# A change to a kernel

A Trainium2 kernel in Tile for eight cores. Each change is traced through the code before it is run; then its result is given, and at the end why.

## The inputs

From the reference program:

~~~python
D_MODEL = 1024
BATCH = 1
SEQ = 512
DEPTH = 1
CHUNK = 64
Q_BLOCK = 128
FOX_HEADS = D_MODEL // 128
FOX_HD = 64
FOX_W = FOX_HEADS * FOX_HD
ML_HEADS = 4
ML_HD = D_MODEL // 8
ML_W = ML_HEADS * ML_HD
CONV_K = 4
N_MEM = 256
X_HEADS = 4
X_HD = D_MODEL // X_HEADS
D_FF = 4 * D_MODEL
N_BRANCH = 2
EPS = 1e-6
SPLIT_SIZES = (FOX_W, FOX_W, FOX_W, FOX_HEADS,
               2 * ML_W, ML_W, ML_W, ML_HEADS, ML_HEADS,
               N_BRANCH * D_MODEL)
IN_WIDTH = sum(SPLIT_SIZES)
SPLIT_POINTS = tuple(int(s) for s in np.cumsum(SPLIT_SIZES)[:-1])
kernel_name = "hybrid_fox_mlstm_gated_trunk"
_drawn_inputs = setup_float32
def setup_float32(seed: int = 0) -> dict:
    key = jax.random.key(0)
    ks = jax.random.split(key, 32)
    f32 = jnp.float32
    def nrm(k, shape, fan_in):
        return jax.random.normal(k, shape, f32) * (fan_in ** -0.5)
    def gain(k, shape):
        return 1.0 + 0.02 * jax.random.normal(k, shape, f32)
    return {
        "x": jax.random.normal(ks[0], (BATCH, SEQ, D_MODEL), f32),
        "mem": jax.random.normal(ks[1], (BATCH, N_MEM, D_MODEL), f32),
        "norm_mix": gain(ks[2], (DEPTH, D_MODEL)),
        "norm_xattn": gain(ks[3], (DEPTH, D_MODEL)),
        "norm_mem": gain(ks[4], (DEPTH, D_MODEL)),
        "norm_mlp": gain(ks[5], (DEPTH, D_MODEL)),
        "w_in": nrm(ks[6], (DEPTH, D_MODEL, IN_WIDTH), D_MODEL),
        "b_fox_f": jax.random.uniform(ks[7], (DEPTH, FOX_HEADS), f32, 2.0, 5.0),
        "b_mlstm_i": 0.1 * jax.random.normal(ks[8], (DEPTH, ML_HEADS), f32),
        "b_mlstm_f": jax.random.uniform(ks[9], (DEPTH, ML_HEADS), f32, 3.0, 6.0),
        "b_gate": 0.01 * jax.random.normal(ks[10], (DEPTH, N_BRANCH * D_MODEL), f32),
        "conv_w": nrm(ks[11], (DEPTH, CONV_K, 2 * ML_W), CONV_K),
        "conv_b": 0.01 * jax.random.normal(ks[12], (DEPTH, 2 * ML_W), f32),
        "mlstm_norm": gain(ks[13], (DEPTH, ML_W)),
        "w_up_fox": nrm(ks[14], (DEPTH, FOX_W, D_MODEL), FOX_W),
        "w_up_mlstm": nrm(ks[15], (DEPTH, ML_W, D_MODEL), ML_W),
        "w_mix_out": nrm(ks[16], (DEPTH, D_MODEL, D_MODEL), D_MODEL),
        "w_xq": nrm(ks[17], (DEPTH, D_MODEL, D_MODEL), D_MODEL),
        "w_xkv": nrm(ks[18], (DEPTH, D_MODEL, 2 * D_MODEL), D_MODEL),
        "w_xo": nrm(ks[19], (DEPTH, D_MODEL, D_MODEL), D_MODEL),
        "w_mlp_in": nrm(ks[20], (DEPTH, D_MODEL, D_FF), D_MODEL),
        "w_mlp_out": nrm(ks[21], (DEPTH, D_FF, D_MODEL), D_FF),
        "norm_final": gain(ks[22], (D_MODEL,)),
    }
def setup_float32(seed=0):
    import zlib
    import numpy as np
    out = dict(_drawn_inputs(seed))
    spreads = {}
    factors = {'norm_mix': 4.647,
     'norm_xattn': 8.0,
     'norm_mem': 8.0,
     'norm_mlp': 9.179,
     'b_mlstm_i': 64.0,
     'b_gate': 8.0,
     'conv_b': 24.327,
     'mlstm_norm': 8.0,
     'norm_final': 22.46}
    for name, (base, spread) in spreads.items():
        noise = np.random.default_rng([zlib.crc32(name.encode()), seed]).standard_normal(out[name].shape)
        drawn = base * np.exp(spread * noise) if base else spread * noise
        out[name] = __import__('jax').numpy.asarray(drawn.astype(out[name].dtype))
    for name, factor in factors.items():
        out[name] = (out[name] * factor).astype(out[name].dtype)
    return out
def setup_inputs():
    return {k: jnp.asarray(v).astype(jnp.bfloat16) for k, v in setup_float32(0).items()}
~~~

## The kernel

This version passes the check below. Parts that the changes do not touch are left out, as marked.

~~~python
from concourse import mybir
import concourse.bass as bass
from concourse.replica_groups import get_cc_xor_peer_info
BF = mybir.dt.bfloat16
F16 = mybir.dt.float16
F32 = mybir.dt.float32
AF = mybir.ActivationFunctionType
ALU = mybir.AluOpType
AX = mybir.AxisListType
G8 = [list(range(8))]
ALL = ("core_a", "core_b", "hbm")
def input_shard_spec():
    return {
        "b_fox_f": (None, ALL),
        "b_mlstm_i": (None, ("core_a", "core_b")),
        "b_mlstm_f": (None, ("core_a", "core_b")),
        "b_gate": (None, ALL),
        "mlstm_norm": (None, ALL),
        "w_mlp_in": (None, None, ("core_b", "hbm")),
        "w_mlp_out": (None, ("core_b", "hbm"), None),
        "w_xq": (None, "hbm", ("core_a", "core_b")),
        "w_xo": (None, ("core_a", "core_b"), "hbm"),
    }
def kernel(tc, ins, outs):
# ... lines 25 to 30 left out
    with ExitStack() as es:
        cst = es.enter_context(tc.tile_pool(name="cst", bufs=1))
        big = es.enter_context(tc.tile_pool(name="big", bufs=1))
        wk = es.enter_context(tc.tile_pool(name="wk", bufs=2))
        ps = es.enter_context(tc.tile_pool(name="ps", bufs=1, space=bass.MemoryType.PSUM))
        def pt_(shape, dt, name, tag, bufs):
            return ps.tile(list(shape), dt, name=name, tag=tag, bufs=bufs)
        def pj(shape=(128, 512), dt=F32, name="pj"):
            return pt_(shape, dt, name, "pj", 2)
        def at(shape=(128, 512), dt=F32, name="at"):
            return pt_(shape, dt, name, "at", 2)
        def tp(shape, dt, name="tp"):
            return pt_(shape, dt, name, "tp", 2)
        def sm(shape, dt=F32, name="sm"):
            return pt_(shape, dt, name, "sm", 1)
        def nm(shape=(128, 512), dt=F32, name="nm"):
            return pt_(shape, dt, name, "nm", 1)
        nc.scalar.preload_act_table_set("natural_log_exp_and_others")
        def POW(ap, n):
            nc.gpsimd.tensor_tensor(out=ap, in0=ap, in1=nhalf[:, 0:n], op=ALU.pow)
        xt = [big.tile([128, 1024], BF, name=f"x{j}") for j in range(4)]
        pra = cst.tile([8, 128], BF, name="pra")
        for j in range(4):
            nc.sync.dma_start(out=xt[j][:], in_=x[j * 128:(j + 1) * 128, :])
            if j == 0:
                nc.sync.dma_start(out=pra[:], in_=ins["norm_mix"][0].rearrange("(k p) -> k p", p=128))
        pid = nc.sync.partition_id()
        head = pid // 2
        wqk = big.tile([128, 8, 128], BF, name="wqk")
        wm = big.tile([128, 8, 128], BF, name="wm")
        NV = 3 + 64 + 128 + 64
        wv = big.tile([128, 8, NV], BF, name="wv", tag="wv")
        wg = big.tile([128, 8, 256], BF, name="wg", tag="wg")
        def win(dst, off, n):
            nc.sync.dma_start(out=dst, in_=w_in[:, :, bass.ds(off, n)])
        win(wv[:, :, 0:1], 1536 + pid, 1)
        win(wv[:, :, 1:2], 3596 + head, 1)
        win(wv[:, :, 2:3], 3592 + head, 1)
        win(wv[:, :, 3:67], 1024 + pid * 64, 64)
        win(wv[:, :, 67:195], 2568 + head * 128, 128)
        win(wv[:, :, 195:259], 3080 + pid * 64, 64)
        prb = cst.tile([48, 128], BF, name="prb")
        for i, n in enumerate(["norm_xattn", "norm_mem", "norm_mlp"]):
            nc.sync.dma_start(out=prb[i * 8:(i + 1) * 8, :], in_=ins[n][0].rearrange("(k p) -> k p", p=128))
        nc.sync.dma_start(out=prb[24:32, :], in_=ins["norm_final"][:].rearrange("(k p) -> k p", p=128))
        nc.sync.dma_start(out=prb[32:34, :], in_=ins["b_gate"][0].rearrange("(k p) -> k p", p=128))
        mt = [big.tile([128, 1024], BF, name=f"m{j}") for j in range(2)]
        for j in range(2):
            nc.sync.dma_start(out=mt[j][:], in_=mem[j * 128:(j + 1) * 128, :])
        win(wm[:], 1544 + (pid % 2) * 512 + head * 128, 128)
        win(wqk[:, :, 0:64], pid * 64, 64)
        win(wqk[:, :, 64:128], 512 + pid * 64, 64)
        def const(shape, dt, val, name, eng=None):
            t = cst.tile(shape, dt, name=name)
            (eng or nc.gpsimd).memset(t[:], val)
            return t
        def ident(dt, name):
            t = const([128, 128], dt, 0.0, name)
            nc.gpsimd.affine_select(out=t[:], in_=t[:], compare_op=ALU.not_equal, fill=1.0, base=0, pattern=[[-1, 128]], channel_multiplier=1)
            return t
        id16 = ident(F16, "id16")
        idb = ident(BF, "idb")
        prc = cst.tile([4, 128], BF, name="prc")
# ... lines 94 to 98 left out
        def zero_bank(t):
            nc.tensor.matmul(t[:], lhsT=zrow[:, 0:128], rhs=zrow[:], start=True, stop=False, skip_group_check=True)
# ... lines 101 to 108 left out
        gb = cst.tile([128, 3], BF, name="gb")
# ... lines 110 to 114 left out
        cb = cst.tile([1, 128], BF, name="cb")
# ... lines 116 to 119 left out
        nc.gpsimd.affine_select(out=pmask[:], in_=pmask[:], compare_op=ALU.is_ge, fill=1e4, base=0, pattern=[[1, 128]], channel_multiplier=-1)
        idf = ident(F32, "idf")
        zero_f = const([128, 1], F32, 0.0, "zero_f")
        gn = cst.tile([128, 64], BF, name="gn")
        gnh = cst.tile([128, 64], F32, name="gnh")
        nc.gpsimd.dma_start(out=gn[:], in_=ins["mlstm_norm"][:, :].to_broadcast([128, 64]))
        qT = big.tile([128, 512], F16, name="qT")
        kT = big.tile([128, 512], F16, name="kT")
# ... lines 128 to 130 left out
        vml = big.tile([128, 4, 129], F16, name="vml")
        nc.gpsimd.memset(vml[:, :, 128:129], 1.0)
        wxkv = big.tile([128, 2, 8, 256], BF, name="wxkv")
        wxk, wxv = wxkv[:, 0], wxkv[:, 1]
        wxq = big.tile([128, 4, 256], BF, name="wxq")
        wxo = big.tile([128, 2, 512], BF, name="wxo")
        xkv = ins["w_xkv"][0].rearrange("(k p) n -> p k n", p=128)
        nc.sync.dma_start(out=wxk, in_=xkv[:, :, bass.ds(head * 256, 256)])
        nc.sync.dma_start(out=wxq[:], in_=ins["w_xq"][0].rearrange("(k p) n -> p k n", p=128))
        win(wg[:], 3600 + pid * 256, 256)
        nc.sync.dma_start(out=wxv, in_=xkv[:, :, bass.ds(1024 + head * 256, 256)])
        nc.sync.dma_start(out=wxo[:], in_=ins["w_xo"][0].rearrange("(k p) n -> p k n", p=128))
        xo_n = big.tile([64, 1024], BF, name="xo_n")
        nc.sync.dma_start(out=xo_n[:], in_=x[bass.ds(pid * 64, 64), :])
        wup = big.tile([128, 8, 1024], BF, name="wup")
        wmix = big.tile([128, 8, 1024], BF, name="wmix")
        w1v = ins["w_mlp_in"][0].rearrange("(k p) n -> p k n", p=128)
        w2v = ins["w_mlp_out"][0].rearrange("(k p) n -> p k n", p=128)
        w1 = [big.tile([128, 8, 256], BF, name=f"w1c{c}") for c in range(4)]
        def load_w1(c):
            nc.sync.dma_start(out=w1[c][:], in_=w1v[:, :, c * 256:(c + 1) * 256])
        par = cst.tile([128, 16], F32, name="par")
        g_mix = par[:, 0:8]
        apid = nc.scalar.partition_id()
        aown = (apid % 2) * 64
        awarm = cst.tile([1, 64], BF, name="awarm")
        dg = cst.tile([128, 4, 128], F16, name="dg")
        xT = big.tile([128, 8, 512], F16, name="xT")
        ssq = cst.tile([128, 4], F32, name="ssq")
        vfx = big.tile([128, 4, 64], F16, name="vfx")
        zn = big.tile([128, 2, 4], F32, name="zn")
        src = big.tile([128, 2, 4], F32, name="src")
        ig = big.tile([128, 2, 4], F32, name="ig")
        nc.vector.memset(ig[:, 0, :], 0.0)
        mo = big.tile([128, 4, 64], F32, name="mo")
        mog = big.tile([128, 4, 64], F32, name="mog")
        ab = big.tile([128, 2, 4], F32, name="ab")
        pab = cst.tile([128, 48], F32, name="pab")
        hbg = cst.tile([128, 2], F32, name="hbg")
        order = ExitStack()
        order.enter_context(tc.manual_schedule(engines={mybir.EngineType.Pool, mybir.EngineType.SP}))
        headsec = ExitStack()
        headsec.enter_context(tc.manual_schedule(engines={mybir.EngineType.PE, mybir.EngineType.Activation, mybir.EngineType.DVE}))
        rr = [wk.tile([128, 1], F32, name="rr", tag="rrx", bufs=4) for _ in range(4)]
        xr = [None] * 4
        xps = [None] * 4
        def sq_(j):
            if j != 1:
                jk = wk.tile([128, 1024], BF, name="jk", tag="jka", bufs=1)
                nc.scalar.activation(out=jk[:], in_=xt[j][:], func=AF.Square, accum_out=ssq[:, j:j + 1])
            else:
                jk = wk.tile([128, 1024], BF, name="jk", tag="jkv", bufs=1)
                nc.vector.scalar_tensor_tensor(out=jk[:], in0=xt[j][:], scalar=1.0, in1=xt[j][:], op0=ALU.mult, op1=ALU.mult, accum_out=ssq[:, j:j + 1])
        def rr_(j):
            nc.scalar.activation(out=rr[j][:], in_=ssq[:, j:j + 1], func=AF.Ln, scale=1.0 / 1024, bias=eps[:])
            nc.scalar.activation(out=rr[j][:], in_=rr[j][:], func=AF.Exp, scale=-0.5)
        def xr_(j):
            xr[j] = wk.tile([128, 1024], F16, name="xr", tag="xr")
            nc.vector.tensor_scalar(out=xr[j][:], in0=xt[j][:], scalar1=rr[j][:], scalar2=None, op0=ALU.mult)
        def xp_(j):
            xps[j] = tp([128, 8, 128], F16, "xtp") if j % 2 == 0 else at([128, 8, 128], F16, "xtp")
            for k in range(8):
                nc.tensor.transpose(xps[j][:, k, :], xr[j][:, k * 128:(k + 1) * 128], id16[:])
        def xT_(j):
            nc.vector.tensor_tensor(out=xT[:, 0:5, j * 128:(j + 1) * 128], in0=xps[j][:, 0:5, :], in1=g_mix[:, 0:5].unsqueeze(2).to_broadcast([128, 5, 128]), op=ALU.mult)
            for k in range(5, 8):
                nc.scalar.activation(out=xT[:, k, j * 128:(j + 1) * 128], in_=xps[j][:, k, :], func=AF.Copy, scale=g_mix[:, k:k + 1])
        nc.scalar.copy(out=awarm[:], in_=onesr[:, bass.ds(aown + 67, 64)])
        nc.scalar.copy(out=awarm[:], in_=onesr[:, bass.ds(131 - aown, 64)])
# ... lines 200 to 202 left out
        sq_(2)
        prt = pj([128, 8], BF, "prt")
        nc.tensor.transpose(prt[:], pra[:], idb[0:8, 0:8])
        xr_(0)
# ... lines 207 to 219 left out
        xp_(3)
        prt = pj([128, 4], BF, "prtc")
        nc.tensor.transpose(prt[:], prc[:], idb[0:4, 0:4])
        xT_(2)
        xT_(3)
        nc.vector.tensor_copy(out=par[:, 8:12], in_=prt[:])
        for i in range(4):
            nc.vector.tensor_scalar(out=dg[:, i, :], in0=id16[:], scalar1=par[:, 8 + i:9 + i], scalar2=None, op0=ALU.mult)
        nc.vector.tensor_scalar(out=gnh[:], in0=gn[:], scalar1=0.5, scalar2=None, op0=ALU.mult)
        pvs = []
        for j in range(4):
            p = (pj if j % 2 == 0 else at)((128, NV), name="pv")
            for k in range(8):
                nc.tensor.matmul(p[:], lhsT=xT[:, k, j * 128:(j + 1) * 128], rhs=wv[:, k, :], start=(k == 0), stop=(k == 7))
            pvs.append(p)
        def evac(j):
            p = pvs[j]
            nc.scalar.copy(out=vfx[:, j, :], in_=p[:, 3:67])
            nc.scalar.copy(out=vml[:, j, 0:64], in_=p[:, bass.ds(aown + 67, 64)])
            nc.scalar.copy(out=vml[:, j, 64:128], in_=p[:, bass.ds(131 - aown, 64)])
        for j in range(4):
# ... lines 241 to 243 left out
            if j < 3:
                evac(j)
        nc.scalar.activation(out=ab[:], in_=zn[:], func=AF.Abs)
        nc.scalar.activation(out=ab[:], in_=ab[:], func=AF.Exp, scale=-1.0)
        nc.scalar.activation(out=ab[:], in_=ab[:], func=AF.Ln, bias=1.0)
        for j in range(3):
            nc.vector.tensor_copy(out=mo[:, j, :], in_=pvs[j][:, 195:259])
        Aall = big.tile([128, 8, 1024], F16, name="Aall", tag="Aall")
        VOall = big.tile([128, 8, 1024], BF, name="VOall", tag="VOall")
        gA = big.tile([128, 8, 2, 64], F16, name="gA")
        yA = big.tile([128, 8, 64], F16, name="yA")
        qk = big.tile([128, 2, 512], F16, name="qk")
        block = ExitStack()
        cc = block.enter_context(tc.collective(replica_groups=G8, shared_outs=[qk[:], yA[:], gA[:], Aall[:], VOall[:]], sems=5))
        def send(i, dst, s_, **kw):
            cc.wait_inc(cc.sems[i], cc.remote_dma_broadcast_einops(dst, s_, remote_sem=cc.sems[i], **kw), acquire=[dst])
        E_ = mybir.EngineType
        shl = big.tile([128, 2, 2, 4], F16, name="shl")
        zc = cst.tile([128, 1], F32, name="zc")
        am = big.tile([128, 2, 4], F32, name="am")
        ahl = big.tile([128, 2, 2, 4], F16, name="ahl")
        Mb = big.tile([128, 512], F32, name="Mb", tag="x1")
        Md = big.tile([128, 4, 128], F32, name="Md")
        mT = big.tile([128, 8, 256], F16, name="mT")
        ssm = cst.tile([128, 2], F32, name="ssm")
        fl = big.tile([128, 4], F32, name="fl")
        fm = big.tile([128, 4, 128], F32, name="fm", tag="x0")
        gS = big.tile([128, 2, 512], F16, name="gS")
        wqT = big.tile([128, 2, 512], BF, name="wqT")
        kTm = big.tile([128, 2, 256], F16, name="kTm")
        vTm = big.tile([128, 2, 256], BF, name="vTm")
        aS = big.tile([128, 4, 256], F16, name="aS")
        rsum = big.tile([128, 4], F32, name="rsum")
        yn = big.tile([128, 4, 128], F16, name="yn")
        yT = big.tile([128, 512], F16, name="yT")
        d = big.tile([128, 4], F32, name="den")
        ssn = big.tile([128, 4], F32, name="ssn")
        u = big.tile([128, 515], F16, name="u")
        nc.gpsimd.memset(u[:, 0:3], 0.0)
        def proj(p, w, ks):
            for k in ks:
                nc.tensor.matmul(p[:], lhsT=w(k), rhs=xT[:, k, :], start=(k == 0), stop=(k == 7))
        sc = 0.25 * 128 ** -0.5
        Eos = {}
        def eo(i):
            n = 384 - 128 * i
            Eo = wk.tile([128, 384], F32, name="Eo", tag="Eo", bufs=3)
            nc.scalar.activation(out=Eo[:, 0:n], in_=Mb[:, (i + 1) * 128:512], func=AF.Exp, scale=-1.0, bias=am[:, 1, i:i + 1])
            Eos[i] = Eo
        W = []
        def mkW(i, s):
            n = 512 - 128 * i
            w = big.tile([128, n], F16, name=f"W{i}")
            if i < 3:
                nc.vector.scalar_tensor_tensor(out=w[:, 128:n], in0=s[:, 128:n], scalar=sc, in1=Eos[i][:, 0:n - 128], op0=ALU.mult, op1=ALU.mult)
            nc.vector.scalar_tensor_tensor(out=w[:, 0:128], in0=s[:, 0:128], scalar=sc, in1=Md[:, i, :], op0=ALU.mult, op1=ALU.mult)
            W.append(w)
        def sml(s, i):
            nc.tensor.matmul(s[:, 0:512 - 128 * i], lhsT=mkT[:, i * 128:(i + 1) * 128], rhs=mqT[:, i * 128:512], start=True, stop=True, skip_group_check=True)
        def sfx(s, j):
            n = 128 * (j + 1)
            nc.tensor.matmul(s[:, j * 128:n], lhsT=id16[:], rhs=negm[:], start=True, stop=False, skip_group_check=True)
            nc.tensor.matmul(s[:, 0:n], lhsT=qT[:, j * 128:(j + 1) * 128], rhs=kT[:, 0:n], start=False, stop=True, skip_group_check=True)
        mxs, prs, pts_, pts = {}, {}, {}, {}
        def mx_(s, j):
            mxs[j] = wk.tile([128, 1], F32, name="mx", bufs=4)
            nc.vector.tensor_reduce(out=mxs[j][:], in_=s[:, 0:128 * (j + 1)], axis=AX.X, op=ALU.max, negate=True)
        def pr_(s, j):
            n = 128 * (j + 1)
            prs[j] = wk.tile([128, 512], F16, name="pr", bufs=4)
            nc.scalar.activation(out=prs[j][:, 0:n], in_=s[:, 0:n], func=AF.Exp, bias=mxs[j][:], accum_out=rsum[:, j:j + 1])
        def ptf(j):
            for i in range(j + 1):
                nc.tensor.transpose(pts_[j][:, i, :], prs[j][:, i * 128:(i + 1) * 128], id16[:])
        def ptc(j):
            pts[j] = wk.tile([128, 4, 128], F16, name="pts", bufs=4)
            if j < 3:
                nc.vector.tensor_copy(out=pts[j][:, 0:j + 1, :], in_=pts_[j][:, 0:j + 1, :])
            else:
                nc.scalar.copy(out=pts[j][:, 0:j + 1, :], in_=pts_[j][:, 0:j + 1, :])
        def odm(j):
            for i in range(j + 1):
                nc.tensor.matmul(od[:, j * 64:(j + 1) * 64], lhsT=pts[j][:, i, :], rhs=vfx[:, i, :], start=False, stop=(i == j), skip_group_check=True)
        def xtp(p, j):
            for k in range(8):
                nc.tensor.transpose(p[:, k, :], xrm[j][:, k * 128:(k + 1) * 128], id16[:])
        def mTc(p, j, q_):
            nc.vector.tensor_tensor(out=mT[:, q_ * 4:q_ * 4 + 4, j * 128:(j + 1) * 128], in0=p[:, q_ * 4:q_ * 4 + 4, :], in1=g_mem[:, q_ * 4:q_ * 4 + 4].unsqueeze(2).to_broadcast([128, 4, 128]), op=ALU.mult)
        def kvm(p, wt, b):
            for k in range(8):
                nc.tensor.matmul(p[:, b, :], lhsT=wt[:, k, b * 128:(b + 1) * 128], rhs=mT[:, k, :], start=(k == 0), stop=(k == 7))
        def kv(wt, dst):
            p = pj((128, 2, 256), name="pkv")
            for b in range(2):
                kvm(p, wt, b)
            nc.scalar.copy(out=dst[:], in_=p[:])
        xrm = [wk.tile([128, 1024], F16, name="xr", tag="xr") for _ in range(2)]
        def xrm_(j):
            nc.vector.tensor_scalar(out=xrm[j][:], in0=mt[j][:], scalar1=ssm[:, j:j + 1], scalar2=None, op0=ALU.mult)
        if True:
            nc.vector.scalar_tensor_tensor(out=src[:], in0=zn[:], scalar=0.0, in1=ab[:], op0=ALU.max, op1=ALU.add)
            nc.vector.tensor_copy(out=shl[:, 0], in_=src[:])
            nc.vector.tensor_tensor(out=shl[:, 1], in0=src[:], in1=shl[:, 0], op=ALU.subtract)
            nc.vector.tensor_scalar(out=zc[:], in0=src[:, 0, 0:1], scalar1=0.0, scalar2=None, op0=ALU.mult)
            pm_ = nm(name="pmx")
            proj(pm_, lambda k: wm[:, k, :], range(8))
            prt2 = pj([128, 34], BF, "prt2")
            nc.tensor.transpose(prt2[:], prb[0:34, :], idb[0:34, 0:34])
            cols = sm([128, 2, 4], name="cols")
            for v in range(2):
                nc.tensor.matmul(cols[:], lhsT=tri1[:], rhs=shl[:, v], start=(v == 0), stop=False, skip_group_check=True)
            for i in range(3):
                for v in range(2):
                    nc.tensor.matmul(cols[:, :, i + 1:4], lhsT=onesh[:], rhs=shl[:, v, :, i:i + 1].to_broadcast([128, 2, 3 - i]), start=False, stop=False, skip_group_check=True)
            nc.scalar.activation(out=awarm[0:1, 0:1], in_=zc[0:1, 0:1], func=AF.Tanh)
            nc.scalar.copy(out=u[:, 3:515], in_=pm_[:])
            evac(3)
# ... lines 361 to 364 left out
            g_xa, g_mem, g_mlp, g_fin = (pab[:, i * 8:(i + 1) * 8] for i in range(4))
            nc.vector.tensor_scalar(out=hbg[:], in0=pab[:, 32:34], scalar1=0.5, scalar2=None, op0=ALU.mult)
            a = pj(name="abc")
            p = pj(name="pqk")
            proj(p, lambda k: wqk[:, k, :], range(2))
            cv = tp([128, 512], F32, "cv")
            nc.tensor.matmul(cv[:], lhsT=cb[:], rhs=onesr[:], start=True, stop=False)
            for t in range(4):
# ... lines 373 to 376 left out
            nc.vector.tensor_copy(out=mo[:, 3, :], in_=pvs[3][:, 195:259])
            nc.scalar.activation(out=mo[:], in_=mo[:], func=AF.Tanh, scale=0.5, bias=zc[:])
            jk = wk.tile([128, 1024], BF, name="jk", tag="jkv", bufs=1)
            nc.vector.scalar_tensor_tensor(out=jk[:], in0=mt[1][:], scalar=1.0, in1=mt[1][:], op0=ALU.mult, op1=ALU.mult, accum_out=ssm[:, 1:2])
            e = wk.tile([128, 512], F32, name="esil", tag="esil")
            nc.scalar.activation(out=e[:], in_=cv[:], func=AF.Tanh, scale=0.5, bias=zc[:])
            jk = wk.tile([128, 1024], BF, name="jk", tag="jka", bufs=1)
            nc.scalar.activation(out=jk[:], in_=mt[0][:], func=AF.Square, accum_out=ssm[:, 0:1])
            nc.vector.scalar_tensor_tensor(out=mog[:], in0=mo[:], scalar=1.0, in1=gnh[:].unsqueeze(1).to_broadcast([128, 4, 64]), op0=ALU.add, op1=ALU.mult)
            proj(p, lambda k: wqk[:, k, :], range(2, 8))
            c = at(name="cbc")
            for i in range(4):
                for v in range(2):
                    nc.tensor.matmul(c[64 + v * 32:96 + v * 32, i * 128:(i + 1) * 128], lhsT=ahl[:, v, 0, i:i + 1].to_broadcast([128, 32]), rhs=id16[:], start=True, stop=True, skip_group_check=True)
            pg0 = tp([128, 512], F32, "pg")
            proj(pg0, lambda k: wg[:, k, 0:128], range(8))
            so = big.tile([128, 512], F16, name="so")
            nc.vector.scalar_tensor_tensor(out=so[:], in0=e[:], scalar=1.0, in1=cv[:], op0=ALU.add, op1=ALU.mult)
            nc.vector.tensor_tensor_scan(Mb[:], a[:], zero_f[:].to_broadcast([128, 512]), 0.0, ALU.max, ALU.max)
            nc.vector.tensor_scalar(out=ssm[:], in0=ssm[:], scalar1=1.0 / 1024, scalar2=1e-6, op0=ALU.mult, op1=ALU.add)
            for arm in tc.SwitchCoreId([E_.Pool], n=128):
                for x_ in (1, 0):
                    peer = get_cc_xor_peer_info(arm.logical, x_, node_id_4=arm.node_id_4)
                    assert peer.peer_dma_mask == 0xFFFF
                    cc.remote_dma(qk[:, arm.logical % 2], so[:], remote_sem=cc.sems[0], pid=peer.peer_pid, routing_id=peer.peer_routing_id, dma_engine_mask=peer.peer_dma_mask)
            cc.wait_inc(cc.sems[0], 32, acquire=[qk[:]])
            mqT, mkT = qk[:, 0], qk[:, 1]
            nc.gpsimd.tensor_copy(out=wup[0:1, 0, 0:1], in_=so[0:1, 0:1])
            nc.sync.dma_start(out=wup[0:64], in_=ins["w_up_fox"][0].rearrange("(r p) n -> p r n", p=64))
            nc.sync.dma_start(out=wup[64:128], in_=ins["w_up_mlstm"][0].rearrange("(r p) n -> p r n", p=64))
            def load_wmix(i, n):
                nc.sync.dma_start(out=wmix[:, i:i + n], in_=ins["w_mix_out"][0].rearrange("(k p) n -> p k n", p=128)[:, i:i + n])
            load_wmix(0, 4)
            load_wmix(4, 2)
            POW(ssm[:], 2)
            nc.gpsimd.tensor_tensor(out=fm[:], in0=Mb[:].rearrange("p (j f) -> p j f", j=4), in1=idf[:].unsqueeze(1).to_broadcast([128, 4, 128]), op=ALU.mult)
            nc.vector.tensor_copy(out=kT[64:128, :], in_=c[64:128, :])
            nc.scalar.activation(out=qT[0:64, :], in_=p[0:64, :], func=AF.Copy, scale=0.125)
            nc.scalar.copy(out=kT[0:64, :], in_=p[64:128, :])
            eo(0)
# ... lines 417 to 419 left out
            eo(2)
            nc.scalar.activation(out=Md[:], in_=Md[:], func=AF.Exp, scale=-1.0)
            nc.scalar.activation(out=gS[:, 0, :], in_=pg0[:], func=AF.Tanh, scale=0.5, bias=hbg[:, 0:1])
            xrm_(0)
            xrm_(1)
# ... lines 425 to 427 left out
            sml(s1, 1)
            s23 = tp((128, 512), F32, "sml")
            sml(s23, 2)
            s3 = s23[:, 256:384]
# ... lines 432 to 435 left out
            den = od[:, 256:260]
            fA = pj(name="sfx")
            fs = [fA, fA[:, 128:384], None, None]
            sfx(fs[0], 0)
            sfx(fs[1], 1)
            fs[2] = pj(name="sfx")
            sfx(fs[2], 2)
            fs[3] = nm(name="sfx")
# ... lines 444 to 450 left out
            mkW(3, s3)
            pg1 = tp([128, 512], F32, "pg")
            proj(pg1, lambda k: wg[:, k, 128:256], range(4))
            xp0 = at([128, 8, 128], F16, "xtp")
# ... lines 455 to 460 left out
            nc.gpsimd.tensor_tensor(out=fl[:], in0=fl[:], in1=ig[:, 1], op=ALU.subtract)
            nc.gpsimd.tensor_scalar(out=fl[:], in0=fl[:], scalar1=40.0, scalar2=None, op0=ALU.min)
            num = pj([128, 4, 128], name="num")
            for j in range(4):
                for i in range(j + 1):
                    nc.tensor.matmul(num[:, j, :], lhsT=W[i][:, (j - i) * 128:(j - i + 1) * 128], rhs=vml[:, i, 0:128], start=(i == 0), stop=(i == j), skip_group_check=True)
                    nc.tensor.matmul(den[:, j:j + 1], lhsT=W[i][:, (j - i) * 128:(j - i + 1) * 128], rhs=vml[:, i, 128:129], start=False, stop=(i == j), skip_group_check=True)
            for j in range(4):
                jk2 = wk.tile([128, 128], BF, name="jk2")
                nc.scalar.activation(out=jk2[:], in_=num[:, j, :], func=AF.Square, accum_out=ssn[:, j:j + 1])
            nc.scalar.activation(out=fl[:], in_=fl[:], func=AF.Exp, scale=2.0, bias=leps[:])
            nc.scalar.activation(out=d[:], in_=den[:], func=AF.Square, scale=1e-3)
            pr_(fs[3], 3)
            pt012 = tp([128, 6, 128], F16, "ptf")
            pts_[0], pts_[1], pts_[2] = pt012[:, 0:1], pt012[:, 1:3], pt012[:, 3:6]
            for j in range(3):
# ... lines 477 to 497 left out
            for k in range(4, 8):
                nc.scalar.activation(out=mT[:, k, 128:256], in_=xp1[:, k, :], func=AF.Copy, scale=g_mem[:, k:k + 1])
            for b in range(2):
                nc.scalar.copy(out=wqT[:, b, :], in_=pwq[:, b].rearrange("p k f -> p (k f)"))
# ... lines 502 to 505 left out
            mTc(xp1, 1, 0)
            pkv = pj((128, 2, 256), name="pkv")
            def kvh(j):
                for b in range(2):
                    for k in range(8):
                        nc.tensor.matmul(pkv[:, b, j * 128:(j + 1) * 128], lhsT=wxk[:, k, b * 128:(b + 1) * 128], rhs=mT[:, k, j * 128:(j + 1) * 128], start=(k == 0), stop=(k == 7), skip_group_check=True)
            kvh(0)
            pyt = tp([128, 512], F16, "pyt")
            for j in range(4):
                nc.tensor.transpose(pyt[:, j * 128:(j + 1) * 128], yn[:, j, :], id16[:])
# ... lines 516 to 519 left out
            proj(pg1, lambda k: wg[:, k, 128:256], range(6, 8))
            nc.scalar.activation(out=gS[:, 1, :], in_=pg1[:], func=AF.Tanh, scale=0.5, bias=hbg[:, 1:2])
            pxo = at([128, 8, 64], BF, "pxo")
            for k in range(8):
                nc.tensor.transpose(pxo[:, k, :], xo_n[:, k * 128:(k + 1) * 128], idb[0:64, 0:64])
            pkw = pj((128, 2, 256), name="pkv")
            send(1, yA[:], yT[:].rearrange("p (s f) -> p s f", s=8), rearrange="R p S f -> S p R f")
            nc.gpsimd.tensor_copy(out=wmix[0:1, 6, 0:1], in_=yT[0:1, 0:1])
            load_wmix(6, 2)
            send(2, gA[:], gS[:].rearrange("p b (s f) -> p b s f", s=8), rearrange="R p b S f -> S p R b f")
            for kk in range(2):
                p = at((128, 2, 256), name="pa") if kk == 0 else nm((128, 2, 256), name="pa")
                for k in range(2):
                    for b in range(2):
                        kb = kk * 2 + k
                        nc.tensor.matmul(p[:, k, :], lhsT=wqT[:, b, kb * 128:(kb + 1) * 128], rhs=kTm[:, b, :], start=(b == 0), stop=(b == 1))
                if kk == 0:
                    nc.scalar.copy(out=aS[:, 0:2, :], in_=p[:])
                else:
                    nc.vector.tensor_copy(out=aS[:, 2:4, :], in_=p[:])
            h0 = big.tile([128, 512], F32, name="h0", tag="x2")
            nc.scalar.copy(out=h0[:], in_=pxo[:].rearrange("p k f -> p (k f)"))
            send(3, Aall[:], aS[:].rearrange("p a b -> p (a b)"), repeat="R p f -> S p R f")
        headsec.close()
        H = (slice(0, 256), slice(256, 512))
        pf = tp((128, 512), F32, "pf")
        pm = tp((128, 512), F32, "pm")
        gf = gA[:, 0:4].rearrange("p r b f -> p (r b f)")
        gm = gA[:, 4:8].rearrange("p r b f -> p (r b f)")
        t1 = big.tile([128, 512], F32, name="t1", tag="x0")
        t2 = big.tile([128, 512], F32, name="t2", tag="x1")
        mg = big.tile([128, 512], F16, name="mg")
        mid = ExitStack()
        mid.enter_context(tc.manual_schedule(engines={E_.PE}))
        def upm(hf):
            for m in range(hf * 4, hf * 4 + 4):
                for r in range(8):
                    nc.tensor.matmul(pf[:, m * 64:(m + 1) * 64], lhsT=wup[0:64, r, m * 128:(m + 1) * 128], rhs=yA[0:64, r, :], start=(r == 0), stop=(r == 7))
                    nc.tensor.matmul(pm[:, m * 64:(m + 1) * 64], lhsT=wup[64:128, r, m * 128:(m + 1) * 128], rhs=yA[64:128, r, :], start=(r == 0), stop=(r == 7))
        def merge(hf):
            s_ = H[hf]
            nc.vector.scalar_tensor_tensor(out=t1[:, s_], in0=gf[:, s_], scalar=1.0, in1=pf[:, s_], op0=ALU.add, op1=ALU.mult)
            nc.vector.scalar_tensor_tensor(out=t2[:, s_], in0=gm[:, s_], scalar=1.0, in1=pm[:, s_], op0=ALU.add, op1=ALU.mult)
            nc.vector.tensor_tensor(out=mg[:, s_], in0=t1[:, s_], in1=t2[:, s_], op=ALU.add)
# ... lines 564 to 570 left out
        voS = big.tile([128, 2, 512], BF, name="voS")
        for mb in range(2):
            p = at(name="pvo")
            for b in range(2):
                nc.tensor.matmul(p[:], lhsT=vTm[:, b, mb * 128:(mb + 1) * 128], rhs=wxo[:, b, :], start=(b == 0), stop=(b == 1))
            (nc.scalar.copy if mb == 0 else nc.vector.tensor_copy)(out=voS[:, mb, :], in_=p[:])
        send(4, VOall[:], voS[:].rearrange("p a b -> p (a b)"), repeat="R p f -> S p R f")
        block.close()
        for c in range(3):
            nc.gpsimd.tensor_copy(out=w1[c][0:1, 0, 0:1], in_=Aall[0:1, 0, 0:1])
            load_w1(c)
        w2 = big.tile([128, 8, 1024], BF, name="w2", tag="wup")
        ph = [nm((128, 256), name="ph"), at((128, 256), name="ph")]
        for h_ in range(2):
            nc.tensor.matmul(ph[h_][:], lhsT=zrow[:, 0:128], rhs=zrow[:, 0:256], start=True, stop=False, skip_group_check=True)
        for hf in range(2):
            for m in range(8):
                for k in range(hf * 4, hf * 4 + 4):
                    nc.tensor.matmul(ph[m // 4][:, (m % 4) * 64:(m % 4 + 1) * 64], lhsT=wmix[:, k, m * 128:(m + 1) * 128], rhs=mg[:, k * 64:(k + 1) * 64], start=False, stop=(k == 7), skip_group_check=True)
        def load_w2(i):
            nc.sync.dma_start(out=w2[:, :, i * 512:(i + 1) * 512], in_=w2v[:, :, i * 512:(i + 1) * 512])
        h1 = big.tile([128, 512], F32, name="h1", tag="m0")
        hn = big.tile([128, 8, 64], F16, name="hn")
        sq = big.tile([128, 512], BF, name="sq1", tag="sq")
        def bc3(ap, n, f):
            return ap.unsqueeze(2).to_broadcast([128, n, f])
        def v3(ap):
            return ap.rearrange("p (k f) -> p k f", f=64)
        for hf in range(2):
            s_ = H[hf]
            nc.vector.scalar_tensor_tensor(out=h1[:, s_], in0=ph[hf][:], scalar=0.5, in1=h0[:, s_], op0=ALU.mult, op1=ALU.add)
            nc.vector.tensor_tensor(out=hn[:, hf * 4:hf * 4 + 4, :], in0=v3(h1[:, s_]), in1=bc3(g_xa[:, hf * 4:hf * 4 + 4], 4, 64), op=ALU.mult)
            nc.scalar.activation(out=sq[:, s_], in_=h1[:, s_], func=AF.Square)
        pl = [at((128, 256), name="pl") for _ in range(2)]
        Av = Aall[:].rearrange("p (h j) (k m) -> p h j k m", j=2, k=4)
        pls = sm([128, 1], name="pls")
        def plm(a_, ks):
            for k in ks:
                for hh in range(2):
                    nc.tensor.matmul(pl[a_][hh * 64:(hh + 1) * 64, :], lhsT=hn[:, k, :], rhs=Av[:, 2 * hh + a_, k // 4, k % 4, :], start=(k == 0), stop=(k == 7), skip_group_check=True)
# ... lines 611 to 616 left out
        plm(1, range(4, 8))
        po = [nm((128, 256), name="po"), pj((128, 256), name="po")]
        for h_ in range(2):
            nc.tensor.matmul(po[h_][:], lhsT=zrow[:, 0:128], rhs=zrow[:, 0:256], start=True, stop=False, skip_group_check=True)
        warm = pj(name="warm")
        for i in range(5):
            nc.tensor.matmul(warm[:], lhsT=id16[:], rhs=Aall[:, 0, 0:512], start=True, stop=True)
        r1 = big.tile([128, 1], F32, name="r1")
        nc.vector.tensor_scalar(out=r1[:], in0=pls[:], scalar1=256.0 / 1024, scalar2=256e-6, op0=ALU.mult, op1=ALU.add)
        POW(r1[:], 1)
        mx = big.tile([128, 2], F32, name="mxx")
        pe = big.tile([128, 512], F16, name="pe", tag="x3")
        pb = big.tile([128, 512], BF, name="pb")
        smx = big.tile([128, 2], F32, name="smx")
        PT = big.tile([128, 4, 128], BF, name="PT")
# ... lines 632 to 636 left out
        for a_ in range(2):
            s_ = H[a_]
            o_ = slice(a_, a_ + 1)
            nc.scalar.activation(out=pe[:, s_], in_=pl[a_][:], func=AF.Exp, scale=r1[:], bias=mx[:, o_], accum_out=smx[:, o_])
            nc.vector.reciprocal(out=smx[:, o_], in_=smx[:, o_])
            nc.vector.tensor_scalar(out=pb[:, s_], in0=pe[:, s_], scalar1=smx[:, o_], scalar2=None, op0=ALU.mult)
            ppt = tp([128, 2, 128], BF, "ppt")
            for i in range(2):
                nc.tensor.transpose(ppt[:, i, :], pb[:, (a_ * 2 + i) * 128:(a_ * 2 + i + 1) * 128], idb[:])
# ... lines 646 to 654 left out
        h2 = big.tile([128, 512], F32, name="h2", tag="m1")
        hn2 = big.tile([128, 8, 64], BF, name="hn2")
        sq = big.tile([128, 512], BF, name="sq2", tag="sq")
        for hf in range(2):
            s_ = H[hf]
            nc.vector.tensor_tensor(out=h2[:, s_], in0=po[hf][:], in1=h1[:, s_], op=ALU.add)
            nc.vector.tensor_tensor(out=hn2[:, hf * 4:hf * 4 + 4, :], in0=v3(h2[:, s_]), in1=bc3(g_mlp[:, hf * 4:hf * 4 + 4], 4, 64), op=ALU.mult)
            nc.scalar.activation(out=sq[:, s_], in_=h2[:, s_], func=AF.Square)
        hP = big.tile([128, 3, 8, 64], BF, name="hP", tag="wv")
        oP = big.tile([128, 3, 512], BF, name="oP")
        oS = big.tile([128, 3, 512], BF, name="oS", tag="wg")
        aT = big.tile([128, 4, 8, 64], BF, name="aT", tag="mT")
        yG = [big.tile([128, 8, 256], BF, name=f"yG{c}", tag=("Aall", "VOall")[c]) for c in range(2)]
        h3 = big.tile([128, 512], F32, name="h3", tag="x0")
        hg = big.tile([128, 512], F32, name="hg", tag="x1")
        sq3 = big.tile([128, 512], BF, name="sq3", tag="x2")
        r2 = big.tile([128, 64], F32, name="r2")
        r2b = r2[:].unsqueeze(1).to_broadcast([128, 4, 64])
        outv = out[0].rearrange("(r p) (h c n) -> c h p r n", p=64, h=2, c=2)
        p1s = [(pj if t % 2 == 0 else at)((128, 8, 64), name="p1") for t in range(4)]
        def part1(t, src_, fs_, ks_=range(8), first=True):
            for f in fs_:
                for k in ks_:
                    nc.tensor.matmul(p1s[t][:, f, :], lhsT=w1[f // 2][:, k, (f % 2) * 128:(f % 2 + 1) * 128], rhs=src_[:, k, :], start=(first and k == 0), stop=(k == 7), skip_group_check=not first)
        def relu2(t):
            rl = wk.tile([128, 8, 64], F32, name="rl", tag="esil")
            nc.scalar.activation(out=rl[:], in_=p1s[t][:], func=AF.Relu)
            nc.vector.tensor_tensor(out=aT[:, t], in0=rl[:], in1=p1s[t][:], op=ALU.mult)
        with tc.collective(replica_groups=G8, shared_outs=[hP[:], oP[:]] + [t_[:] for t_ in yG], sems=9) as cc:
            def send_peers(i, todo):
                for arm in tc.SwitchCoreId([mybir.EngineType.Pool], n=128):
                    for x_, dst, s_ in todo:
                        peer = get_cc_xor_peer_info(arm.logical, x_ + 1, node_id_4=arm.node_id_4)
                        assert peer.peer_dma_mask == 0xFFFF
                        cc.remote_dma(dst, s_, remote_sem=cc.sems[i + x_], pid=peer.peer_pid, routing_id=peer.peer_routing_id, dma_engine_mask=peer.peer_dma_mask)
                for x_, dst, s_ in todo:
                    cc.wait_inc(cc.sems[i + x_], 16, acquire=[dst])
            send_peers(0, [(x_, hP[:, x_], hn2[:]) for x_ in range(3)])
            nc.gpsimd.tensor_copy(out=w1[3][0:1, 0, 0:1], in_=hn2[0:1, 0, 0:1])
            load_w1(3)
            for i in range(2):
                nc.gpsimd.tensor_copy(out=w2[0:1, 0, i * 512:i * 512 + 1], in_=hn2[0:1, 0, 0:1])
                load_w2(i)
            def part2(x_):
                ps_ = [tp((128, 512), F32, "p2")] * 2 if x_ < 2 else [tp((128, 256), F32, "p2") for _ in range(2)]
                for h_ in range(2):
                    for m in range(4 * h_, 4 * h_ + 4):
                        o_ = m if x_ < 2 else m % 4
                        for f in range(8):
                            nc.tensor.matmul(ps_[h_][:, o_ * 64:(o_ + 1) * 64], lhsT=w2[:, f, m * 128:(m + 1) * 128], rhs=aT[:, x_ + 1, f, :], start=(f == 0), stop=(f == 7))
                    if x_ == 2:
                        nc.scalar.copy(out=oS[:, x_, H[h_]], in_=ps_[h_][:])
                        send_peers(3 + h_, [(x_, oP[:, x_, H[h_]], oS[:, x_, H[h_]])])
                if x_ < 2:
                    nc.scalar.copy(out=oS[:, x_], in_=ps_[0][:])
                    send_peers(3, [(x_, oP[:, x_], oS[:, x_])])
            with tc.manual_schedule(engines={mybir.EngineType.PE}):
                nc.tensor.matmul(p1s[0][:].rearrange("p k f -> p (k f)"), lhsT=zrow[:, 0:128], rhs=zrow[:], start=True, stop=False, skip_group_check=True)
                for kh in range(2):
                    part1(0, hn2, range(6), range(4 * kh, 4 * kh + 4), False)
                pq = nm([128, 64], name="pq")
                pq2 = sm([128, 1], name="pq2")
                e3 = big.tile([128, 1], F32, name="e3")
                for k in range(8):
                    nc.tensor.matmul(pq[:], lhsT=onesb[:], rhs=sq[:, k * 64:(k + 1) * 64], start=(k == 0), stop=(k == 7))
                nc.vector.tensor_scalar(out=r2[:], in0=pq[:], scalar1=1.0 / 1024, scalar2=1e-6, op0=ALU.mult, op1=ALU.add)
                for h_ in range(2):
                    nc.vector.tensor_tensor(out=v3(h2[:, H[h_]]), in0=v3(h2[:, H[h_]]), in1=r2b, op=ALU.mult)
                for q_ in range(2):
                    for k in range(8):
                        nc.tensor.matmul(pq2[q_ * 64:(q_ + 1) * 64, :], lhsT=sq[:, k * 64:(k + 1) * 64], rhs=onesb[:, 0:1], start=(k == 0), stop=(k == 7), skip_group_check=True)
                nc.vector.tensor_scalar(out=e3[:], in0=pq2[:], scalar1=1.0 / 1024, scalar2=1e-6, op0=ALU.mult, op1=ALU.add)
                nc.vector.tensor_tensor(out=e3[:], in0=e3[:], in1=e3[:], op=ALU.mult)
                nc.vector.tensor_scalar(out=e3[:], in0=e3[:], scalar1=1e-6, scalar2=None, op0=ALU.mult)
                part1(1, hP[:, 0], range(6))
                part1(2, hP[:, 1], range(6))
                part1(0, hn2, range(6, 8), range(8), False)
                relu2(0)
                part1(1, hP[:, 0], range(6, 8))
                relu2(1)
                part1(2, hP[:, 1], range(6, 8))
                relu2(2)
                part1(3, hP[:, 2], range(8))
                relu2(3)
                for x_ in range(3):
                    part2(x_)
                po_ = [at((128, 256), name="p2o") for _ in range(2)]
                for h_ in range(2):
                    p = po_[h_]
                    nc.tensor.matmul(p[:], lhsT=zrow[:, 0:128], rhs=zrow[:, 0:256], start=True, stop=False, skip_group_check=True)
                    for m in range(4):
                        for f in range(8):
                            nc.tensor.matmul(p[:, m * 64:(m + 1) * 64], lhsT=w2[:, f, (h_ * 4 + m) * 128:(h_ * 4 + m + 1) * 128], rhs=aT[:, 0, f, :], start=False, stop=False, skip_group_check=True)
                    for x_ in range(2):
                        nc.tensor.matmul(p[:], lhsT=idb[:], rhs=oP[:, x_, H[h_]], start=False, stop=False, skip_group_check=True)
                prr = sm([128, 1], name="prr")
                pyo = pj((128, 512), name="pyo")
                def fold(h_):
                    p = po_[h_]
                    nc.tensor.matmul(p[:], lhsT=idb[:], rhs=oP[:, 2, H[h_]], start=False, stop=True, skip_group_check=True)
                    nc.vector.tensor_tensor(out=h3[:, H[h_]], in0=p[:], in1=h2[:, H[h_]], op=ALU.add)
                    nc.scalar.activation(out=sq3[:, H[h_]], in_=h3[:, H[h_]], func=AF.Square)
                    nc.vector.tensor_tensor(out=v3(hg[:, H[h_]]), in0=v3(h3[:, H[h_]]), in1=bc3(g_fin[:, 4 * h_:4 * h_ + 4], 4, 64), op=ALU.mult)
                def sums(h_):
                    for kk in range(4 * h_, 4 * h_ + 4):
                        for q_ in range(2):
                            nc.tensor.matmul(prr[q_ * 64:(q_ + 1) * 64, :], lhsT=sq3[:, kk * 64:(kk + 1) * 64], rhs=onesb[:, 0:1], start=(kk == 0), stop=(kk == 7), skip_group_check=True)
                def turn(h_):
                    for k in range(4):
                        kk = h_ * 4 + k
                        nc.tensor.transpose(pyo[h_ * 64:(h_ + 1) * 64, k * 128:(k + 1) * 128], hg[:, kk * 64:(kk + 1) * 64], idf[:])
                fold(0)
                fold(1)
                sums(0)
                turn(0)
                sums(1)
                turn(1)
            r3 = wk.tile([128, 1], F32, name="r3")
            nc.vector.scalar_tensor_tensor(out=r3[:], in0=prr[:], scalar=1.0 / 1024, in1=e3[:], op0=ALU.mult, op1=ALU.add)
            POW(r3[:], 1)
            yR = [big.tile([128, 256], BF, name=f"yR{c}") for c in range(2)]
            nc.vector.tensor_scalar(out=yR[0][:], in0=pyo[:, H[0]], scalar1=r3[:], scalar2=None, op0=ALU.mult)
            nc.scalar.activation(out=yR[1][:], in_=pyo[:, H[1]], func=AF.Copy, scale=r3[:])
            incs = [cc.remote_dma_broadcast_einops(yG[c][:], yR[c][:], remote_sem=cc.sems[7 + c], repeat="R p f -> S p R f") for c in range(2)]
            for c in range(2):
                cc.wait_inc(cc.sems[7 + c], incs[c], acquire=[yG[c][:]])
            for c in range(2):
                for h_ in range(2):
                    (nc.sync if h_ == 0 else nc.scalar).dma_start(out=outv[c, h_], in_=yG[c][h_ * 64:(h_ + 1) * 64])
        order.close()
~~~

## The check

Each version is built for the chip and then run in the instruction-level simulator with its race detector on. The run must end, and the outputs must be finite and agree with the reference within bounds. A version can fail by a data race, a semaphore race, a deadlock, NaN or inf, wrong values, a read of memory that it has not written, or a refusal by the build. The simulator fills memory that was never written with NaN and refuses most reads of bytes that still belong to an earlier tile. Tile gives a tile its slot at its first write; tiles of one tag take their slots in the order in which the code first writes them, while other ready work may be reordered; a deadlock over slots is found when the kernel is built.

## Change 1, to the kernel above

~~~diff
--- before.py
+++ after.py
@@ -766,8 +766,8 @@
                 fold(0)
                 fold(1)
                 sums(0)
+                sums(1)
                 turn(0)
-                sums(1)
                 turn(1)
             r3 = wk.tile([128, 1], F32, name="r3")
             nc.vector.scalar_tensor_tensor(out=r3[:], in0=prr[:], scalar=1.0 / 1024, in1=e3[:], op0=ALU.mult, op1=ALU.add)
@@ -775,9 +775,15 @@
             yR = [big.tile([128, 256], BF, name=f"yR{c}") for c in range(2)]
             nc.vector.tensor_scalar(out=yR[0][:], in0=pyo[:, H[0]], scalar1=r3[:], scalar2=None, op0=ALU.mult)
             nc.scalar.activation(out=yR[1][:], in_=pyo[:, H[1]], func=AF.Copy, scale=r3[:])
-            incs = [cc.remote_dma_broadcast_einops(yG[c][:], yR[c][:], remote_sem=cc.sems[7 + c], repeat="R p f -> S p R f") for c in range(2)]
-            for c in range(2):
-                cc.wait_inc(cc.sems[7 + c], incs[c], acquire=[yG[c][:]])
+            for arm in tc.SwitchCoreId([mybir.EngineType.Pool], n=128):
+                r = arm.logical % 8
+                peer = get_cc_xor_peer_info(arm.logical, r, node_id_4=arm.node_id_4)
+                for c in range(2):
+                    cc.remote_dma(yG[c][:, r], yR[c][:], remote_sem=cc.sems[7 + c], pid=peer.peer_pid, routing_id=peer.peer_routing_id, dma_engine_mask=peer.peer_dma_mask)
+                if r == 0:
+                    tot = sum(bin(get_cc_xor_peer_info(arm.logical, q, node_id_4=arm.node_id_4).peer_dma_mask).count("1") for q in range(8))
+                    for c in range(2):
+                        cc.wait_inc(cc.sems[7 + c], tot, acquire=[yG[c][:]])
             for c in range(2):
                 for h_ in range(2):
                     (nc.sync if h_ == 0 else nc.scalar).dma_start(out=outv[c, h_], in_=yG[c][h_ * 64:(h_ + 1) * 64])
~~~

### Trace

1. The diff has two hunks.
   - Hunk one moves `sums(1)` ahead of `turn(0)`. It touches `prr` (tag `sm`, PSUM), `pyo` (tag `pj`, PSUM), `sq3` and `hg`.
   - Hunk two replaces the two broadcasts of `yR[c]` into `yG[c]`, and the two unconditional `cc.wait_inc` calls, with a Pool `SwitchCoreId`. It touches `yG[c][:, r]`, `yR[c]`, `cc.sems[7]` and `cc.sems[8]`.
   - The four output DMAs are unchanged.

2. Does the moved `sums(1)` disturb an accumulation? `sums(0)` runs kk = 0..3 and `sums(1)` runs kk = 4..7, both into `prr[q_*64:(q_+1)*64, :]`. At kk=0, q_=0 the start flag covers partitions 0-63; at kk=0, q_=1 it covers 64-127. The Trainium skill states that on trn2 the start clears a bank over the 32-partition quadrants written, so neither half clears the other. `turn` writes `pyo`, which has a different tag and so a different bank. The last kk=7 still follows kk=0..6. The order among the sums is unchanged.

3. Are the operands of the moved calls ready? `fold(1)` is traced before both and writes `sq3[:, H[1]]` on Activation. Tile orders that write before the matmuls that read it. PE waits a little earlier for it, and `fold(1)` needs nothing from `turn(0)`. The hunk alters timing only.

4. Are the shapes of the new copies right? `yG[c]` is [128, 8, 256] in BF, so `yG[c][:, r]` is [128, 256], as is `yR[c]`. With r in 0..7 the index stays in bounds. The old `repeat="R p f -> S p R f"` put rank R's block at the same place, so block order at a full receiver is kept. Both operands are SBUF, legal for a DMA.

5. Who receives? `r = arm.logical % 8`, then the peer is `arm.logical` xor `r`. Logical 0: r=0, peer 0. Logical 3: r=3, peer 3^3 = 0. Logical 7: r=7, peer 0. Logical 11: r=3, peer 8. Thus every core targets the core whose low three bits are zero. For the eight-core group that is one core, whose eight blocks r = 0..7 all arrive. The other seven receive nothing into `yG`.

6. Does the receiver's wait match its arrivals? `tot` adds the mask bit counts for q = 0..7, seen from the receiver. If every mask is 0xFFFF that is 8 × 16 = 128 on each of `sems[7]` and `sems[8]`. Core q sends with xor distance q, and a narrower mask lowers both sides alike, provided the peer information is symmetric. Each semaphore has one wait, for the full total, so no smaller subset can meet it. On the receiving core the later reads of `yG` follow that acquire.

7. What holds the other seven cores before the output DMAs? Only `if r == 0:` contains `cc.wait_inc(..., acquire=[yG[c][:]])`. In arms r = 1..7 there is no `wait_inc` and no incoming increment. They pass the switch and reach the unconditional `dma_start(out=outv[c, h_], in_=yG[c][h_ * 64:(h_ + 1) * 64])`.

8. What bytes do those seven cores read? `yG[0]` has `tag="Aall"` and `yG[1]` has `tag="VOall"`. A `yG` tile spans 8 × 256 × 2 = 4096 bytes per partition; the earlier `Aall` and `VOall` span 8 × 1024 × 2 = 16384 each. The printed code writes `yG` only through the remote copies. On core 1, for example, `yG[0][0:64]` is read with no writer at all under that name, and the slot still holds the `Aall` data that `send(3, ...)` delivered.

9. Could the trace hide this? As traced, the collective's `shared_outs` and the receiving arm's acquire name `yG`, so the slot may be assigned without complaint. Execution on core 1 nevertheless takes an arm that writes nothing locally. The check refuses most reads of bytes that still belong to an earlier tile. If it did not, these cores would emit F16 attention products reinterpreted as BF: wrong values.

10. Is there an earlier fault? The sends of `yR[c]` on r ≠ 0 have no wait after them, but `yR` is not rewritten. Whether the builder accepts a `wait_inc` inside one arm is not settled by printed lines. Whether only one core's output is compared is also unprinted, but the read itself occurs on every core.

11. The ranking puts the stale read in step 8 first: it is certain on seven cores under any schedule. Wrong outputs would be its consequence if allowed through, and a builder refusal of the conditional wait is a lesser possibility. The forecast is a refused read of `yG` on a core with r ≠ 0.

Verdict before the run: it reads memory that it has not written, or goes out of bounds (chance of passing: 17 in 100).

### Result

The version read memory that it had not written, or went out of bounds.

~~~text
concourse.bass_interp.WorkerFailure: Worker process crashed during simulation: 4 (exit code 1), 5 (exit code 1), 6 (exit code 1), 7 (exit code 1), 8 (exit code 1)
Worker 4 raised RuntimeError: Attempt to read data for sbuf tensor yG0_1461 (id: 155) accessed memory that's potentially conflicting with
- Aall_399 (line 251, id: 78)
(The other workers' errors are in this exception's `raised`, and on stderr.)
~~~

## Trying a fix

Steps 7 and 8 found this fault. The message's `yG0_1461` (id 155) is `yG[0]`, read by the output DMAs; `Aall_399` (id 78, line 251) is the earlier tile of the slot `tag="Aall"`. The listing names workers 4 to 8 and details only worker 4. The reads must stay on the core that receives, so they belong beside its waits.

~~~diff
--- before.py
+++ after.py
@@ -785,6 +785,6 @@
                     for c in range(2):
                         cc.wait_inc(cc.sems[7 + c], tot, acquire=[yG[c][:]])
-            for c in range(2):
-                for h_ in range(2):
-                    (nc.sync if h_ == 0 else nc.scalar).dma_start(out=outv[c, h_], in_=yG[c][h_ * 64:(h_ + 1) * 64])
+                    for c in range(2):
+                        for h_ in range(2):
+                            nc.gpsimd.dma_start(out=outv[c, h_], in_=yG[c][h_ * 64:(h_ + 1) * 64])
         order.close()
~~~

With the four stores inside the receiving arm, no other core reads `yG`, and the stores wait for that arm's own total. They go to the Pool queue because the switch covers only Pool. The main risk is that the other cores leave `out` unwritten: if their outputs are compared, the stale read was hiding wrong or missing values. The peer masks behind `tot` are a smaller risk. Chance of passing: 45 in 100.

The patched version was refused by the build.

~~~text
(Matmult: I-2993)Source Kernel "test_kernel:timed_kernel"File "kernel.py",line 765 [INTERNAL_ERROR] [NCC_IBIR151] PSUM partition on transpose matrix multiplication outputs must be 0, got partition 64 instead! - Please open a support ticket at https:/issues/new. You may also be able to obtain more information using the 'XLA_IR_DEBUG' and 'XLA_HLO_DEBUG' environment variables.
~~~

### A second try, on top of the first

The message no longer names `yG0_1461`, but a build refusal comes before the simulator and does not show whether the first fault is gone. The new message, NCC_IBIR151 at line 765, wants transpose outputs to start at PSUM partition 0 and got 64. Line 765 stands just before `fold(0)` at 766, so it is the `nc.tensor.transpose` in `turn`. With `h_ = 1` its output is `pyo[64:128, ...]`, which starts at 64. The passing kernel has the same line; why it was refused only now is not shown. The new order, which puts `turn(1)` directly after `turn(0)`, is at most a likely influence. A plain matmul with `hg` as `lhsT` and `idf` as `rhs` gives the same transpose, and `pq2` and `prr` already take plain matmul outputs at partition 64.

~~~diff
--- before.py
+++ after.py
@@ -763,5 +763,5 @@
                     for k in range(4):
                         kk = h_ * 4 + k
-                        nc.tensor.transpose(pyo[h_ * 64:(h_ + 1) * 64, k * 128:(k + 1) * 128], hg[:, kk * 64:(kk + 1) * 64], idf[:])
+                        nc.tensor.matmul(pyo[h_ * 64:(h_ + 1) * 64, k * 128:(k + 1) * 128], lhsT=hg[:, kk * 64:(kk + 1) * 64], rhs=idf[:], start=True, stop=True, skip_group_check=True)
                 fold(0)
                 fold(1)
~~~

The refused instruction is gone, and an F32 product with the identity keeps the values closely. Each `start=True` clears only bits over its quadrants, while the finished columns keep their data, so the eight blocks stand. Two doubts remain: the refusal may have had another trigger that is not visible, and the seven cores that write no `out` may be compared. Both weigh more than the arithmetic. Chance of passing: 50 in 100.

The patched version passed the check.

The stores now run on the receiving core, behind its waits, so the stale read is cured. With the matmuls in `turn` the refusal is gone. The run does not show what set it off: the guessed "likely influence" of the new order has no support, since change 1 had that order and reached simulation. Given up are the split over the `sync` and `scalar` queues, and `out` on the other seven cores. The patched version was not run on a chip.

## Why change 1 failed

The rule that decides the case comes from the stated check: most reads of bytes that still belong to an earlier tile are refused. As called here, `cc.wait_inc` only declares an expected count, which later uses of the acquired buffer wait for. It cannot supply bytes to a core to which no block was sent: declared there too, it would have left the stores waiting for increments that never come. Before the change the broadcast delivered every block of `yG` to every core, and the waits ran unconditionally, so the stores after them were safe on all eight.

The second fault is known only from the build's own message, which asks that the output of a transpose on the TensorEngine start at PSUM partition 0. Plain matmul outputs at partition 64 are accepted, as `pq2` and `prr` show. Why the build accepted the same line in the kernel before the change is not shown.

On a chip the seven cores would store old bytes of the `Aall` and `VOall` slots to their `out` (not run).

The trace in hindsight. The forecast was right. Steps 5, 7 and 8 decided it. One remark in step 9 is too wide: only `yG[0]` would show F16 bytes read as BF, since `yG[1]` lies on `VOall`, which is BF already. Recounted: 3 xor 3 = 0, 7 xor 7 = 0, 11 xor 3 = 8; 8 × 16 = 128; 8 × 256 × 2 = 4096 bytes; 8 × 1024 × 2 = 16384 bytes. Step 10 left open whether a `wait_inc` inside one arm is accepted; the patched version keeps it there, so it is. Step 10's other doubt, which cores' outputs are compared, is narrowed: the patched version, in which only the `r == 0` core stores, passes. Step 9's guess that the slot may be assigned without complaint held, since the failure came in simulation. The trace did not foresee the refusal of the transpose in `turn`, a line that the change moved calls around but did not edit.

To carry over. When an all-to-all broadcast is replaced by copies to one receiver inside a core switch, check that every later read of the destination runs only on cores where those bytes have been written, because statements after the switch run on all cores.
